# A change to a kernel

A Trainium2 kernel in Tile for eight cores. Each change is traced through the code before it is run; then its result is given, and at the end why.

## The inputs

From the reference program:

~~~python
D_MODEL = 1024
BATCH = 1
SEQ = 1024
DEPTH = 1
HEAD_DIM = 64
GRID_W = 64
NA_HEADS = 8
NA_KH_MAX = 8
NA_KW = 16
NA_QCB = NA_KW
NA_SPAN = 2 * NA_KW
SW_HEADS = 8
SW_KV_HEADS = 2
SW_WINDOW = 128
SW_BLOCK = 128
T5_BUCKETS = 32
T5_MAX_DIST = 128
FFN_HIDDEN = -(-8 * D_MODEL // (3 * 256)) * 256
A_W = NA_HEADS * HEAD_DIM
B_QW = SW_HEADS * HEAD_DIM
B_KVW = SW_KV_HEADS * HEAD_DIM
IN_WIDTHS = [A_W, A_W, A_W, B_QW, B_KVW, B_KVW, D_MODEL, D_MODEL]
IN_WIDTH = sum(IN_WIDTHS)
IN_SPLITS = list(np.cumsum(IN_WIDTHS)[:-1])
RMS_EPS = 1e-6
NEG_INF = -1e30
kernel_name = "hybrid_natten_swa_gated_encoder_block"
_drawn_inputs = setup_float32
def setup_float32(seed: int = 0) -> dict:
    key = jax.random.key(0)
    ks = jax.random.split(key, 18)
    f32 = jnp.float32
    def w(k, shape, fan_in):
        return jax.random.normal(k, shape, f32) * fan_in ** -0.5
    def gain(k, shape):
        return 1.0 + 0.05 * jax.random.normal(k, shape, f32)
    return {
        "x": jax.random.normal(ks[0], (BATCH, SEQ, D_MODEL), f32),
        "norm_mix": gain(ks[1], (DEPTH, D_MODEL)),
        "w_in": w(ks[2], (DEPTH, D_MODEL, IN_WIDTH), D_MODEL),
        "q_norm_a": gain(ks[3], (DEPTH, HEAD_DIM)),
        "k_norm_a": gain(ks[4], (DEPTH, HEAD_DIM)),
        "rpb_a": 0.1 * jax.random.normal(ks[5], (DEPTH, 2 * NA_KH_MAX - 1, 2 * NA_KW - 1, NA_HEADS), f32),
        "q_norm_b": gain(ks[6], (DEPTH, HEAD_DIM)),
        "k_norm_b": gain(ks[7], (DEPTH, HEAD_DIM)),
        "sink_b": 1.0 + 0.5 * jax.random.normal(ks[8], (DEPTH, SW_HEADS), f32),
        "t5_table": 0.1 * jax.random.normal(ks[9], (T5_BUCKETS, SW_HEADS), f32),
        "w_branch_a": w(ks[10], (DEPTH, A_W, D_MODEL), A_W),
        "w_branch_b": w(ks[11], (DEPTH, B_QW, D_MODEL), B_QW),
        "w_out": w(ks[12], (DEPTH, D_MODEL, D_MODEL), D_MODEL),
        "norm_ffn": gain(ks[13], (DEPTH, D_MODEL)),
        "w_gate": w(ks[14], (DEPTH, D_MODEL, FFN_HIDDEN), D_MODEL),
        "w_up": w(ks[15], (DEPTH, D_MODEL, FFN_HIDDEN), D_MODEL),
        "w_down": w(ks[16], (DEPTH, FFN_HIDDEN, D_MODEL), FFN_HIDDEN),
    }
def setup_float32(seed=0):
    import zlib
    import numpy as np
    out = dict(_drawn_inputs(seed))
    spreads = {}
    factors = {'norm_mix': 5.489,
     'q_norm_a': 8.0,
     'k_norm_a': 8.0,
     'rpb_a': 6.878,
     'q_norm_b': 8.0,
     'k_norm_b': 8.0,
     'sink_b': 8.0,
     't5_table': 8.0,
     'norm_ffn': 6.508}
    for name, (base, spread) in spreads.items():
        noise = np.random.default_rng([zlib.crc32(name.encode()), seed]).standard_normal(out[name].shape)
        drawn = base * np.exp(spread * noise) if base else spread * noise
        out[name] = __import__('jax').numpy.asarray(drawn.astype(out[name].dtype))
    for name, factor in factors.items():
        out[name] = (out[name] * factor).astype(out[name].dtype)
    return out
def setup_inputs():
    return {k: jnp.asarray(v).astype(jnp.bfloat16) for k, v in setup_float32(0).items()}
~~~

## The kernel

This version passes the check below. Lines that stand in the diff are not repeated here, as marked.

~~~python
import numpy as np
import ml_dtypes
import concourse.bass as bass
from concourse import mybir
BF = mybir.dt.bfloat16
F16 = mybir.dt.float16
F32 = mybir.dt.float32
AF = mybir.ActivationFunctionType
ALU = mybir.AluOpType
AX = mybir.AxisListType
ALL = ("core_a", "core_b", "hbm")
GROUPS = [list(range(8))]
NEG = -1e30
EPS = 1e-6
SPAN = [0, 8, 24, 32]
TYPE = [0, 1, 1, 2]
def input_shard_spec():
    return {
        "rpb_a": (None, None, None, ALL),
        "sink_b": (None, ALL),
        "t5_table": (None, ALL),
    }
def _t5_onehot():
    rel = np.arange(-128, 129)
    half, max_exact = 16, 8
    ret = (rel > 0).astype(np.int32) * half
    n = np.abs(rel)
    large = max_exact + (np.log(np.maximum(n, 1) / max_exact) / np.log(128 / max_exact) * (half - max_exact)).astype(np.int32)
    large = np.minimum(large, half - 1)
    bucket = ret + np.where(n < max_exact, n, large)
    oh = np.zeros((32, 512), np.float32)
    mask = np.full((1, 512), NEG, np.float32)
    for i, b in enumerate(bucket):
        oh[b, 127 + i] = 1.0
        mask[0, 127 + i] = 0.0
    return oh.astype(ml_dtypes.bfloat16), mask
def kernel(tc, ins, outs):
    nc = tc.nc
    pid = nc.partition_id()
    out = outs[0][0]
    x = ins["x"][0]
    w_in = ins["w_in"][0]
    onehot_np, mask_np = _t5_onehot()
    c_onehot = nc.inline_tensor(onehot_np, name="c_onehot")
# ... lines 45 to 158 stand in the diff
        for i in range(4):
            t_ = rp.tile([128, 2, 1024], BF, tag="ring", bufs=NRING, name="wab")
            nc.sync.dma_start(out=t_[0:64], in_=wba_v[:, 2 * i:2 * i + 2])
            nc.sync.dma_start(out=t_[64:128], in_=wbb_v[:, 2 * i:2 * i + 2])
# ... lines 163 to 203 stand in the diff
            nc.scalar.activation(sq[:], pj[:, 0:256], AF.Square)
# ... lines 205 to 332 stand in the diff
            junk = wp.tile([128, 1024], BF, tag="junk", bufs=1, name="junk")
            nc.scalar.activation(junk[:, 0:512], x2[:, hf * 512:(hf + 1) * 512], AF.Square, accum_out=ss2[:, hf:hf + 1])
# ... lines 335 to 379 stand in the diff
~~~

## The check

Each version is built for the chip and then run in the instruction-level simulator with its race detector on. The run must end, and the outputs must be finite and agree with the reference within bounds. A version can fail by a data race, a semaphore race, a deadlock, NaN or inf, wrong values, a read of memory that it has not written, or a refusal by the build. The simulator fills memory that was never written with NaN and refuses most reads of bytes that still belong to an earlier tile. Tile gives a tile its slot at its first write; tiles of one tag take their slots in the order in which the code first writes them, while other ready work may be reordered; a deadlock over slots is found when the kernel is built.

## Change 1, to the kernel above

~~~diff
--- before.py
+++ after.py
@@ -45,114 +45,106 @@
     c_mask = nc.inline_tensor(mask_np, name="c_mask")
     c_neg = nc.inline_tensor(np.full((16, 3 * 15 * 32), NEG, np.float32).astype(ml_dtypes.bfloat16), name="c_neg")
     c_ident = nc.inline_tensor(np.eye(128, dtype=np.float16), name="c_ident")
-    c_flip = nc.inline_tensor(np.eye(128)[::-1].astype(ml_dtypes.bfloat16), name="c_flip")
     sel_np = np.zeros((2, 64, 4, 2, 32), np.float32)
     for j in range(4):
         for r in range(2):
             for c in range(32):
                 sel_np[r, SPAN[j] + c, j, r, c] = 1.0
-    c_sel = nc.inline_tensor(sel_np.reshape(128, 256).astype(ml_dtypes.bfloat16), name="c_sel")
+    cb_np = np.concatenate([np.eye(128), np.eye(128)[::-1], sel_np.reshape(128, 256)], axis=1)
+    c_b = nc.inline_tensor(cb_np.astype(ml_dtypes.bfloat16), name="c_b")
     rskew = nc.dram_tensor("rskew", [3, 16, 15, 32], BF)
     tbrow = nc.dram_tensor("tbrow", [1, 512], BF)
     with tc.sbuf_pool(name="const", bufs=1) as cp, \
          tc.sbuf_pool(name="work", bufs=2) as wp, \
          tc.sbuf_pool(name="ring", bufs=1) as rp, \
          tc.psum_pool(name="ps", bufs=1) as pp:
-        def psA(dt=F32, shape=(128, 512)):
-            return pp.tile(list(shape), dt, tag="pa", bufs=3, name="pa")
-        def psB(dt=F32, shape=(128, 512)):
-            return pp.tile(list(shape), dt, tag="pb", bufs=3, name="pb")
-        def psC(dt=F32, shape=(128, 512)):
-            return pp.tile(list(shape), dt, tag="pc", bufs=2, name="pc")
+        def ps(tag, shape=(128, 512), dt=F32):
+            return pp.tile(list(shape), dt, tag=tag, bufs=2, name="ps_" + tag)
+        nc.scalar.preload_act_table_set("natural_log_exp_and_others")
+        cb = cp.tile([128, 512], BF, name="cb")
+        nc.scalar.dma_start(out=cb[:], in_=c_b[:, :])
+        identb, flip, sel = cb[:, 0:128], cb[:, 128:256], cb[:, 256:512].rearrange("p (j c) -> p j c", j=4)
         ident = cp.tile([128, 128], F16, name="ident")
         nc.scalar.dma_start(out=ident[:], in_=c_ident[:, :])
-        sel = cp.tile([128, 4, 64], BF, name="sel")
-        nc.scalar.dma_start(out=sel[:].rearrange("p j c -> p (j c)"), in_=c_sel[:, :])
         g_mix = cp.tile([128, 8], BF, name="g_mix")
         nc.scalar.dma_start(out=g_mix[:], in_=ins["norm_mix"][0].rearrange("(k p) -> p k", p=128))
-        rpb = ins["rpb_a"]
-        rt = rpb[0, 0:1, 0:1, 0:1]
-        nc.gpsimd.dma_start(out=rskew.ap().rearrange("a b c d -> (a b c d)").rearrange("(p f) -> p f", p=16), in_=c_neg[:, :])
-        def src(off, ap):
-            return bass.AP(tensor=rt.tensor, offset=rt.offset + off, ap=ap)
-        def dst(off, ap):
-            t = rskew.ap()
-            return bass.AP(tensor=t.tensor, offset=off, ap=ap)
-        TS = 16 * 480
-        nc.gpsimd.dma_start(out=dst(TS, [[481, 16], [32, 15], [1, 16]]), in_=src(7, [[0, 16], [31, 15], [1, 16]]))
-        nc.gpsimd.dma_start(out=dst(8 * 480, [[481, 8], [32, 15], [1, 16]]), in_=src(7, [[0, 8], [31, 15], [1, 16]]))
-        nc.gpsimd.dma_start(out=dst(2 * TS + 8, [[481, 9], [32, 15], [1, 16]]), in_=src(7, [[0, 9], [31, 15], [1, 16]]))
-        for c in range(8):
-            nc.gpsimd.dma_start(out=dst(c * 480, [[32, 15], [1, 16]]), in_=src(15 - c, [[31, 15], [1, 16]]))
-        for c in range(9, 16):
-            nc.gpsimd.dma_start(out=dst(2 * TS + c * 480 + 16, [[32, 15], [1, 16]]), in_=src(15 - c, [[31, 15], [1, 16]]))
-        xs = []
+        xs = [wp.tile([128, 1024], BF, tag="x", bufs=8, name="xt") for _ in range(8)]
+        wq = cp.tile([128, 8, 384], BF, tag="wq", name="wq")
+        wv = w_in.rearrange("(k p) c -> p k c", p=128)
         def load_x(t):
-            xt = wp.tile([128, 1024], BF, tag="x", bufs=4, name="xt")
-            nc.sync.dma_start(out=xt[:], in_=x[t * 128:(t + 1) * 128, :])
-            xs.append(xt)
-        wq = cp.tile([128, 8, 384], BF, name="wq")
-        wv = w_in.rearrange("(k p) c -> p k c", p=128)
-        load_x(0)
-        load_x(1)
+            nc.sync.dma_start(out=xs[t][:], in_=x[t * 128:(t + 1) * 128, :])
         kv = pid // 4
+        for t in range(3):
+            load_x(t)
         for i, off in ((0, pid * 64), (2, pid * 64 + 512), (1, pid * 64 + 1536), (3, kv * 64 + 2048), (4, kv * 64 + 2176), (5, pid * 64 + 1024)):
             nc.sync.dma_start(out=wq[:, :, i * 64:(i + 1) * 64], in_=wv[:, :, bass.ds(off, 64)])
-        for t in range(2, 8):
+        for t in range(3, 8):
             load_x(t)
-        eps1 = cp.tile([128, 1], F32, name="eps1")
-        nc.vector.memset(eps1[:], EPS)
-        eps64 = cp.tile([128, 1], F32, name="eps64")
-        nc.vector.memset(eps64[:], 64 * EPS)
-        gains = cp.tile([128, 2], BF, name="gains")
-        for i, (n, p0) in enumerate((("q_norm_a", 0), ("k_norm_a", 0), ("q_norm_b", 64), ("k_norm_b", 64))):
-            nc.scalar.dma_start(out=gains[p0:p0 + 64, i % 2:i % 2 + 1], in_=ins[n][0].rearrange("(p o) -> p o", o=1))
-        gain = cp.tile([128, 2], F32, name="gain")
-        nc.vector.tensor_copy(gain[:, 0:1], gains[:, 0:1])
-        nc.vector.tensor_scalar(out=gain[:, 1:2], in0=gains[:, 1:2], scalar1=8.0, scalar2=None, op0=ALU.mult)
-        g_ffn = cp.tile([128, 8], BF, name="g_ffn")
-        nc.scalar.dma_start(out=g_ffn[:], in_=ins["norm_ffn"][0].rearrange("(k p) -> p k", p=128))
-        sink = cp.tile([128, 1], BF, name="sink")
-        nc.scalar.dma_start(out=sink[:], in_=ins["sink_b"][0:1, 0:1].to_broadcast([128, 1]))
-        sinkf = cp.tile([128, 1], F32, name="sinkf")
-        nc.vector.tensor_copy(sinkf[:], sink[:])
+        x_own = cp.tile([128, 1024], BF, name="x_own")
+        nc.sync.dma_start(out=x_own[:], in_=x[bass.ds(pid * 128, 128), :])
         t5 = cp.tile([32, 1], BF, name="t5")
         nc.scalar.dma_start(out=t5[:], in_=ins["t5_table"][:, :])
         onehot = cp.tile([32, 512], BF, name="onehot")
         nc.scalar.dma_start(out=onehot[:], in_=c_onehot[:, :])
         mask = cp.tile([1, 512], F32, name="mask")
         nc.scalar.dma_start(out=mask[:], in_=c_mask[:, :])
-        bias_a = cp.tile([128, 2, 3, 384], BF, name="bias_a")
-        nc.gpsimd.memset(bias_a[:], NEG)
+        gains = cp.tile([128, 2], BF, name="gains")
+        for i, (n, p0) in enumerate((("q_norm_a", 0), ("k_norm_a", 0), ("q_norm_b", 64), ("k_norm_b", 64))):
+            nc.scalar.dma_start(out=gains[p0:p0 + 64, i % 2:i % 2 + 1], in_=ins[n][0].rearrange("(p o) -> p o", o=1))
+        sink = cp.tile([128, 1], BF, name="sink")
+        nc.scalar.dma_start(out=sink[:], in_=ins["sink_b"][0:1, 0:1].to_broadcast([128, 1]))
+        g_ffn = cp.tile([128, 8], BF, name="g_ffn")
+        nc.scalar.dma_start(out=g_ffn[:], in_=ins["norm_ffn"][0].rearrange("(k p) -> p k", p=128))
+        rt = ins["rpb_a"][0, 0:1, 0:1, 0:1]
+        nc.gpsimd.dma_start(out=rskew.ap().rearrange("a b c d -> (a b c d)").rearrange("(p f) -> p f", p=16), in_=c_neg[:, :])
+        def src(off, ap):
+            return bass.AP(tensor=rt.tensor, offset=rt.offset + off, ap=ap)
+        def dst(off, ap):
+            return bass.AP(tensor=rskew.ap().tensor, offset=off, ap=ap)
+        TS = 16 * 480
+        nc.gpsimd.dma_start(out=dst(TS, [[481, 16], [32, 15], [1, 16]]), in_=src(7, [[0, 16], [31, 15], [1, 16]]))
+        nc.gpsimd.dma_start(out=dst(8 * 480, [[481, 8], [32, 15], [1, 16]]), in_=src(7, [[0, 8], [31, 15], [1, 16]]))
+        nc.gpsimd.dma_start(out=dst(2 * TS + 8, [[481, 9], [32, 15], [1, 16]]), in_=src(7, [[0, 9], [31, 15], [1, 16]]))
+        nc.gpsimd.dma_start(out=dst(0, [[32, 15], [480, 8], [1, 16]]), in_=src(15, [[31, 15], [-1, 8], [1, 16]]))
+        nc.gpsimd.dma_start(out=dst(2 * TS + 9 * 480 + 16, [[32, 15], [480, 7], [1, 16]]), in_=src(6, [[31, 15], [-1, 7], [1, 16]]))
+        eps1 = cp.tile([128, 1], F32, name="eps1")
+        nc.vector.memset(eps1[:], EPS)
+        bias_r = cp.tile([128, 2, 3, 384], BF, tag="br", name="bias_r")
+        nc.vector.memset(bias_r[:], NEG)
+        gain = cp.tile([128, 2], F32, name="gain")
+        nc.vector.tensor_scalar(out=gain[:, 0:1], in0=gains[:, 0:1], scalar1=-1.0, scalar2=None, op0=ALU.mult)
+        nc.vector.tensor_scalar(out=gain[:, 1:2], in0=gains[:, 1:2], scalar1=8.0, scalar2=None, op0=ALU.mult)
+        nsink = cp.tile([128, 1], F32, name="nsink")
+        nc.vector.tensor_scalar(out=nsink[:], in0=sink[:], scalar1=-1.0, scalar2=None, op0=ALU.mult)
         for r in range(16):
             g, rs = r // 8, min(max(r - 4, 0), 8)
-            kr0 = 4 * g
-            c0 = (rs - kr0) * 32
+            c0 = (rs - 4 * g) * 32
             p0 = (r - 8 * g) * 16
-            nc.gpsimd.dma_start(out=bias_a[p0:p0 + 16, g, :, c0:c0 + 256],
+            nc.gpsimd.dma_start(out=bias_r[p0:p0 + 16, g, :, c0:c0 + 256],
                                 in_=dst((rs - r + 7) * 32, [[480, 16], [TS, 3], [1, 256]]))
-        tb_ps = psC()
+        bias_a = cp.tile([128, 2, 3, 384], BF, name="bias_a")
+        for g in range(2):
+            nc.gpsimd.tensor_scalar(out=bias_a[:, g], in0=bias_r[:, g], scalar1=-1.0, scalar2=None, op0=ALU.mult)
+        tb_ps = ps("o")
         nc.tensor.matmul(tb_ps[0:1, :], lhsT=t5[:], rhs=onehot[:], start=True, stop=True)
         tb_sb = cp.tile([1, 512], BF, name="tb_sb")
         nc.vector.tensor_tensor(out=tb_sb[:], in0=tb_ps[0:1, :], in1=mask[:], op=ALU.add)
         nc.scalar.dma_start(out=tbrow[:, :], in_=tb_sb[:])
         bias_f = cp.tile([128, 384], BF, name="bias_f")
-        tbt = tbrow.ap()
-        nc.scalar.dma_start(out=bias_f[:], in_=bass.AP(tensor=tbt.tensor, offset=0, ap=[[1, 128], [1, 384]]))
-        flip = cp.tile([128, 128], BF, name="flip")
-        nc.scalar.dma_start(out=flip[:], in_=c_flip[:, :])
-        bb_ps = psC()
-        nc.tensor.matmul(bb_ps[:, 0:384], lhsT=flip[:], rhs=bias_f[:], start=True, stop=True)
+        nc.scalar.dma_start(out=bias_f[:], in_=bass.AP(tensor=tbrow.ap().tensor, offset=0, ap=[[1, 128], [1, 384]]))
         bias_b = cp.tile([128, 384], BF, name="bias_b")
-        nc.vector.tensor_copy(bias_b[:], bb_ps[:, 0:384])
+        sb_mid = [cp.tile([128, 385], F32, name=f"sb_mid{i}") for i in range(3)]
+        sb_end = [cp.tile([128, 257], F32, name=f"sb_end{i}") for i in range(2)]
+        for s in sb_mid:
+            nc.gpsimd.tensor_copy(s[:, 384:385], nsink[:])
+        for s in sb_end:
+            nc.gpsimd.tensor_copy(s[:, 256:257], nsink[:])
         NRING = 22
         def ring(shape, src_ap, name):
             t_ = rp.tile(shape, BF, tag="ring", bufs=NRING, name=name)
             nc.sync.dma_start(out=t_[:], in_=src_ap)
             return t_
         wgate_in = [ring([128, 8, 256], wv[:, :, 2304 + h * 256:2304 + (h + 1) * 256], "wgi") for h in range(8)]
-        x_own = cp.tile([128, 1024], BF, name="x_own")
-        nc.sync.dma_start(out=x_own[:], in_=x[bass.ds(pid * 128, 128), :])
         wab = []
         wba_v = ins["w_branch_a"][0].rearrange("(h d) n -> d h n", d=64)
         wbb_v = ins["w_branch_b"][0].rearrange("(h d) n -> d h n", d=64)
@@ -163,41 +155,52 @@
             wab.append(t_)
         wo_v = ins["w_out"][0].rearrange("(k p) n -> p k n", p=128)
         wo = [ring([128, 2, 1024], wo_v[:, 2 * i:2 * i + 2], "wo") for i in range(4)]
-        ffn_w = []
         wg_v = ins["w_gate"][0].rearrange("(k p) n -> p k n", p=128)
         wu_v = ins["w_up"][0].rearrange("(k p) n -> p k n", p=128)
         wd_v = ins["w_down"][0].rearrange("(k p) n -> p k n", p=128)
+        ffn_w = []
         for j in range(11):
             gt = ring([128, 8, 256], wg_v[:, :, j * 256:(j + 1) * 256], "gt")
             ut = ring([128, 8, 256], wu_v[:, :, j * 256:(j + 1) * 256], "ut")
-            dt_ = ring([128, 2, 1024], wd_v[:, 2 * j:2 * j + 2, :], "dt_")
-            ffn_w.append((gt, ut, dt_))
+            ffn_w.append((gt, ut))
+        dn_w = []
+        for hf in range(2):
+            for i in range(0, 22, 4):
+                n = min(4, 22 - i)
+                dn_w.append(ring([128, n, 512], wd_v[:, i:i + n, hf * 512:(hf + 1) * 512], "dn"))
         wg16 = cp.tile([128, 8, 384], F16, name="wg16")
-        for i in range(6):
-            nc.vector.tensor_tensor(out=wg16[:, :, i * 64:(i + 1) * 64], in0=wq[:, :, i * 64:(i + 1) * 64],
-                                    in1=g_mix[:].unsqueeze(2).to_broadcast([128, 8, 64]), op=ALU.mult)
-        hT = cp.tile([128, 8, 8, 128], F16, tag="big", name="hT")
+        for k in range(8):
+            nc.vector.tensor_scalar(out=wg16[:, k], in0=wq[:, k], scalar1=g_mix[:, k:k + 1], scalar2=None, op0=ALU.mult)
+        hT = cp.tile([128, 8, 8, 128], BF, tag="big", name="hT")
         qT = cp.tile([128, 1024], F16, name="qT")
         kT = cp.tile([128, 1024], F16, name="kT")
         qv = qT[0:64].rearrange("p (g j r c) -> p g j r c", g=2, j=4, r=8)
+        kvw = kT[0:64].rearrange("p (r c) -> p r c", c=64)
         v_a = cp.tile([128, 4, 4, 64], BF, name="v_a")
         v_t = cp.tile([128, 8, 128], BF, name="v_t")
-        for t in range(8):
-            xt = xs[t]
+        stat = {}
+        def norm_stats(xt, name):
             junk = wp.tile([128, 1024], BF, tag="junk", bufs=1, name="junk")
             ss = wp.tile([128, 1], F32, tag="ss", bufs=4, name="ss")
             nc.scalar.activation(junk[:], xt[:], AF.Square, accum_out=ss[:])
-            rx = wp.tile([128, 1], F32, tag="rx", bufs=4, name="rx")
-            nc.scalar.activation(rx[:], ss[:], AF.Sqrt, bias=eps1[:], scale=1.0 / 1024)
-            nc.vector.reciprocal(rx[:], rx[:])
-            h = wp.tile([128, 1024], F16, tag="h", bufs=2, name="h")
-            nc.vector.tensor_scalar(out=h[:], in0=xt[:], scalar1=rx[:], scalar2=None, op0=ALU.mult)
-            tp = psB(F16, (128, 8, 128))
+            rx = wp.tile([128, 1], F32, tag="rx", bufs=10, name="rx")
+            nc.scalar.activation(rx[:], ss[:], AF.Ln, bias=eps1[:], scale=1.0 / 1024)
+            nc.scalar.activation(rx[:], rx[:], AF.Exp, scale=-0.5)
+            return ss, rx
+        def st_x(t):
+            ss, rx = norm_stats(xs[t], "x")
+            ev = wp.tile([128, 1], F32, tag="ev", bufs=4, name="ev")
+            nc.vector.tensor_scalar(out=ev[:], in0=ss[:], scalar1=64 * EPS / 1024, scalar2=64 * EPS * EPS, op0=ALU.mult, op1=ALU.add)
+            stat[t] = (rx, ev)
+            tp = ps("tp", (128, 8, 128), BF)
             for k in range(8):
-                nc.tensor.transpose(tp[:, k], h[:, k * 128:(k + 1) * 128], ident[:])
-            nc.vector.tensor_copy(hT[:, t, 0:4], tp[:, 0:4])
-            nc.scalar.copy(hT[:, t, 4:8], tp[:, 4:8])
-            pj = psA()
+                nc.tensor.transpose(tp[:, k], xs[t][:, k * 128:(k + 1) * 128], identb)
+            nc.vector.tensor_copy(hT[:, t, 0:5], tp[:, 0:5])
+            nc.scalar.copy(hT[:, t, 5:8], tp[:, 5:8])
+        qks = {}
+        def st_proj(t):
+            rx, ev = stat[t]
+            pj = ps("pj")
             for k in range(8):
                 nc.tensor.matmul(pj[:, 0:384], lhsT=hT[:, t, k], rhs=wg16[:, k], start=(k == 0), stop=(k == 7))
             sq = wp.tile([128, 256], F32, tag="sq", bufs=2, name="sq")
@@ -205,128 +208,174 @@
             sr = wp.tile([128, 4], F32, tag="sr", bufs=2, name="sr")
             nc.vector.tensor_reduce(out=sr[:], in_=sq[:].rearrange("p (h d) -> p h d", d=64), axis=AX.X, op=ALU.add)
             rr = wp.tile([128, 4], F32, tag="rr", bufs=2, name="rr")
-            nc.scalar.activation(rr[:], sr[:], AF.Sqrt, bias=eps64[:])
-            nc.vector.reciprocal(rr[:], rr[:])
-            qk = wp.tile([128, 256], F16, tag="qk", bufs=2, name="qk")
+            nc.scalar.activation(rr[:], sr[:], AF.Ln, bias=ev[:])
+            nc.scalar.activation(rr[:], rr[:], AF.Exp, scale=-0.5)
+            nc.scalar.activation(v_t[:, t], pj[:, 256:384], AF.Copy, scale=rx[:])
+            qk = wp.tile([128, 256], F16, tag="qk", bufs=3, name="qk")
             nc.vector.tensor_tensor(out=qk[:].rearrange("p (h d) -> p h d", d=64), in0=pj[:, 0:256].rearrange("p (h d) -> p h d", d=64),
                                     in1=rr[:].unsqueeze(2).to_broadcast([128, 4, 64]), op=ALU.mult)
-            nc.scalar.copy(v_t[:, t], pj[:, 256:384])
-            tq = psB(F16, (128, 2, 128))
+            qks[t] = qk
+        def st_qk(t):
+            qk = qks[t]
+            tq = ps("tp", (128, 2, 128), F16)
             nc.tensor.transpose(tq[:, 0], qk[:, 0:128], ident[:])
             nc.tensor.transpose(tq[:, 1], qk[:, 128:256], ident[:])
+            nc.vector.tensor_scalar(out=kT[:, t * 128:(t + 1) * 128], in0=tq[:, 1], scalar1=gain[:, 1:2], scalar2=None, op0=ALU.mult)
             nc.vector.tensor_scalar(out=qT[64:128, t * 128:(t + 1) * 128], in0=tq[64:128, 0], scalar1=gain[64:128, 0:1], scalar2=None, op0=ALU.mult)
             nc.vector.tensor_scalar(out=qv[:, t // 4, :, 2 * (t % 4):2 * (t % 4) + 2, :], in0=tq[0:64, 0].rearrange("p (r j c) -> p j r c", r=2, j=4),
                                     scalar1=gain[0:64, 0:1], scalar2=None, op0=ALU.mult)
-            nc.vector.tensor_scalar(out=kT[:, t * 128:(t + 1) * 128], in0=tq[:, 1], scalar1=gain[:, 1:2], scalar2=None, op0=ALU.mult)
             if t % 2 == 1:
                 G = t // 2
-                pv = psC()
+                pv = ps("o")
                 for j in range(4):
                     for r2 in range(2):
                         nc.tensor.matmul(pv[r2 * 64:(r2 + 1) * 64, j * 64:(j + 1) * 64], lhsT=sel[:, j], rhs=v_t[:, 2 * G + r2, 64:128],
                                          start=True, stop=True)
                 nc.scalar.copy(v_a[:, G], pv[:, 0:256].rearrange("p (j d) -> p j d", d=64))
-        OT = cp.tile([128, 8, 128], BF, name="OT")
+        OT = wp.tile([128, 8, 128], BF, tag="x", bufs=8, name="OT")
         OTf = OT[:].rearrange("p s t -> p (s t)")
-        def softmax_tail(s_ap, m, n, nkeys):
-            nm = wp.tile([128, 1], F32, tag="nm", bufs=4, name="nm")
-            nc.vector.tensor_scalar(out=nm[:], in0=m[:], scalar1=-1.0, scalar2=None, op0=ALU.mult)
+        blk = {}
+        def st_score(kind, n):
+            s_ps = ps("s")
+            m = wp.tile([128, 1], F32, tag="m", bufs=4, name="m")
+            if kind == "a":
+                g, j = n // 4, n % 4
+                nk = 352 if g == 0 else 384
+                ne = nk
+                nc.tensor.matmul(s_ps[:, 0:nk], lhsT=qT[0:64, n * 128:(n + 1) * 128],
+                                 rhs=kvw[:, 4 * g:4 * g + nk // 32, SPAN[j]:SPAN[j] + 32], start=True, stop=True)
+                s = wp.tile([128, 384], F32, tag="s", bufs=3, name="s")
+                bias, init = bias_a[:, g, TYPE[j], 0:nk], 1e30
+                vs = [v_a[0:min(128, nk - c * 128), g + c, j] for c in range(3)]
+            else:
+                lo, hi = max(0, n - 1), min(8, n + 2)
+                nk = (hi - lo) * 128
+                ne = nk + 1
+                b0 = (lo - n + 1) * 128
+                nc.tensor.matmul(s_ps[:, 0:nk], lhsT=qT[64:128, n * 128:(n + 1) * 128], rhs=kT[64:128, lo * 128:hi * 128], start=True, stop=True)
+                s = sb_end[n // 7] if n in (0, 7) else sb_mid[n % 3]
+                bias, init = bias_b[:, b0:b0 + nk], nsink[:]
+                vs = [v_t[:, lo + c, 0:64] for c in range(hi - lo)]
+            nc.vector.tensor_tensor_reduce(out=s[:, 0:nk], in0=s_ps[:, 0:nk], in1=bias, scale=1.0, scalar=init,
+                                           op0=ALU.add, op1=ALU.min, accum_out=m[:])
             p = wp.tile([128, 385], F16, tag="p", bufs=3, name="p")
             sm = wp.tile([128, 1], F32, tag="sm", bufs=4, name="sm")
-            nc.scalar.activation(p[:, 0:n], s_ap, AF.Exp, bias=nm[:], accum_out=sm[:])
+            nc.scalar.activation(p[:, 0:ne], s[:, 0:ne], AF.Exp, bias=m[:], scale=-1.0, accum_out=sm[:])
             rs = wp.tile([128, 1], F32, tag="rs", bufs=4, name="rs")
             nc.vector.reciprocal(rs[:], sm[:])
             pn = wp.tile([128, 384], F16, tag="pn", bufs=3, name="pn")
-            nc.vector.tensor_scalar(out=pn[:, 0:nkeys], in0=p[:, 0:nkeys], scalar1=rs[:], scalar2=0.5, op0=ALU.mult, op1=ALU.mult)
-            return pn
-        def transpose_p(pn, nk):
-            tp = psB(F16, (128, 3, 128))
-            nch = (nk + 127) // 128
-            for c in range(nch):
+            nc.vector.tensor_scalar(out=pn[:, 0:nk], in0=p[:, 0:nk], scalar1=rs[:], scalar2=None, op0=ALU.mult)
+            blk[kind, n] = [pn, nk, vs]
+        def st_pt(kind, n):
+            pn, nk, vs = blk[kind, n]
+            tp = ps("tp", (128, 3, 128), F16)
+            pT = wp.tile([128, 3, 128], F16, tag="pT", bufs=3, name="pT")
+            full, w = nk // 128, nk % 128
+            for c in range((nk + 127) // 128):
+                cw = min(128, nk - c * 128)
+                nc.tensor.transpose(tp[0:cw, c], pn[:, c * 128:c * 128 + cw], ident[:])
+            nc.scalar.copy(pT[:, 0:full], tp[:, 0:full])
+            if w:
+                nc.vector.tensor_copy(pT[0:w, full], tp[0:w, full])
+            blk[kind, n].append(pT)
+        o_of = {}
+        def st_o(kind, n):
+            pn, nk, vs, pT = blk[kind, n]
+            h = n // 4
+            if n % 4 == 0:
+                o_of[kind] = ps("o")
+            o = o_of[kind][0:64] if kind == "a" else o_of[kind][64:128]
+            for c, v in enumerate(vs):
                 w = min(128, nk - c * 128)
-                nc.tensor.transpose(tp[0:w, c], pn[:, c * 128:c * 128 + w], ident[:])
-            pT = wp.tile([128, 3, 128], F16, tag="pT", bufs=3, name="pT")
-            full = nk // 128
-            nc.vector.tensor_copy(pT[:, 0:full], tp[:, 0:full])
-            if nk % 128:
-                w = nk % 128
-                nc.vector.tensor_copy(pT[0:w, full], tp[0:w, full])
-            return pT
-        kvw = kT[0:64].rearrange("p (r c) -> p r c", c=64)
-        for g in range(2):
-            nk = 352 if g == 0 else 384
-            o_ps = psC()
-            for j in range(4):
-                s_ps = psA()
-                nc.tensor.matmul(s_ps[:, 0:nk], lhsT=qT[0:64, (g * 4 + j) * 128:(g * 4 + j + 1) * 128],
-                                 rhs=kvw[:, 4 * g:4 * g + nk // 32, SPAN[j]:SPAN[j] + 32], start=True, stop=True)
-                s = wp.tile([128, 384], F32, tag="s", bufs=3, name="s")
-                m = wp.tile([128, 1], F32, tag="m", bufs=4, name="m")
-                nc.vector.tensor_tensor_reduce(out=s[:, 0:nk], in0=s_ps[:, 0:nk], in1=bias_a[:, g, TYPE[j], 0:nk], scale=1.0,
-                                               scalar=NEG, op0=ALU.add, op1=ALU.max, accum_out=m[:])
-                pn = softmax_tail(s[:, 0:nk], m, nk, nk)
-                pT = transpose_p(pn, nk)
-                for c in range(3):
-                    w = min(128, nk - c * 128)
-                    nc.tensor.matmul(o_ps[0:64, j * 128:(j + 1) * 128], lhsT=v_a[0:w, g + c, j], rhs=pT[0:w, c],
-                                     start=(c == 0), stop=(c == 2))
-            nc.vector.tensor_copy(OTf[0:64, g * 512:(g + 1) * 512].rearrange("p (r j c) -> p j r c", r=8, j=4),
-                                  o_ps[0:64].rearrange("p (j r c) -> p j r c", j=4, r=8))
-        for half in range(2):
-            o_ps = psC()
-            for b in range(4):
-                n = half * 4 + b
-                lo, hi = max(0, n - 1), min(8, n + 2)
-                nk = (hi - lo) * 128
-                b0 = (lo - n + 1) * 128
-                s_ps = psA()
-                nc.tensor.matmul(s_ps[:, 0:nk], lhsT=qT[64:128, n * 128:(n + 1) * 128], rhs=kT[64:128, lo * 128:hi * 128], start=True, stop=True)
-                s = wp.tile([128, 385], F32, tag="sb", bufs=3, name="sb")
-                m = wp.tile([128, 1], F32, tag="m", bufs=4, name="m")
-                nc.vector.tensor_tensor_reduce(out=s[:, 0:nk], in0=s_ps[:, 0:nk], in1=bias_b[:, b0:b0 + nk], scale=1.0,
-                                               scalar=sinkf[:], op0=ALU.add, op1=ALU.max, accum_out=m[:])
-                nc.vector.tensor_copy(s[:, nk:nk + 1], sinkf[:])
-                pn = softmax_tail(s[:, 0:nk + 1], m, nk + 1, nk)
-                pT = transpose_p(pn, nk)
-                for c in range(hi - lo):
-                    nc.tensor.matmul(o_ps[64:128, b * 128:(b + 1) * 128], lhsT=v_t[:, lo + c, 0:64], rhs=pT[:, c],
-                                     start=(c == 0), stop=(c == hi - lo - 1))
-            nc.vector.tensor_copy(OTf[64:128, half * 512:(half + 1) * 512], o_ps[64:128])
-        hTo = cp.tile([128, 8, 128], BF, name="hTo")
-        nc.vector.tensor_tensor(out=hTo[:], in0=hT[:, bass.ds(pid, 1)].rearrange("p o k t -> p (o k) t"),
-                                in1=g_mix[:].unsqueeze(2).to_broadcast([128, 8, 128]), op=ALU.mult)
-        tg = cp.tile([128, 16, 128], F16, name="tg")
-        for q4 in range(4):
-            gp = psA(F32, (128, 4, 128))
-            for i in range(4):
-                c = q4 * 4 + i
-                for k in range(8):
-                    nc.tensor.matmul(gp[:, i], lhsT=wgate_in[c // 2][:, k, (c % 2) * 128:(c % 2) * 128 + 128], rhs=hTo[:, k], start=(k == 0), stop=(k == 7))
-            nc.scalar.activation(tg[:, q4 * 4:(q4 + 1) * 4], gp[:], AF.Tanh, scale=0.5)
-        orecv = cp.tile([128, 8, 128], BF, name="orecv")
+                nc.tensor.matmul(o[:, (n % 4) * 128:(n % 4 + 1) * 128], lhsT=v, rhs=pT[0:w, c], start=(c == 0), stop=(c == len(vs) - 1))
+            if n % 4 == 3:
+                if kind == "a":
+                    nc.vector.tensor_copy(OTf[0:64, h * 512:(h + 1) * 512].rearrange("p (r j c) -> p j r c", r=8, j=4),
+                                          o.rearrange("p (j r c) -> p j r c", j=4, r=8))
+                else:
+                    nc.scalar.copy(OTf[64:128, h * 512:(h + 1) * 512], o)
+        hTo = wp.tile([128, 8, 128], BF, tag="x", bufs=8, name="hTo")
+        eg = cp.tile([128, 16, 128], F32, name="eg")
+        gp_of = {}
+        def st_own():
+            _, rx = norm_stats(x_own, "own")
+            ho = wp.tile([128, 1024], F16, tag="x", bufs=8, name="ho")
+            nc.gpsimd.tensor_scalar(out=ho[:], in0=x_own[:], scalar1=rx[:], scalar2=None, op0=ALU.mult)
+            tp = ps("tp", (128, 8, 128), F16)
+            for k in range(8):
+                nc.tensor.transpose(tp[:, k], ho[:, k * 128:(k + 1) * 128], ident[:])
+            nc.vector.tensor_tensor(out=hTo[:], in0=tp[:], in1=g_mix[:].unsqueeze(2).to_broadcast([128, 8, 128]), op=ALU.mult)
+        def st_gate(c):
+            if c % 4 == 0:
+                gp_of[0] = ps("pj", (128, 4, 128))
+            for k in range(8):
+                nc.tensor.matmul(gp_of[0][:, c % 4], lhsT=wgate_in[c // 2][:, k, (c % 2) * 128:(c % 2) * 128 + 128], rhs=hTo[:, k], start=(k == 0), stop=(k == 7))
+            if c % 4 == 3:
+                nc.scalar.activation(eg[:, c - 3:c + 1], gp_of[0][:], AF.Exp, scale=-1.0)
+                nc.gpsimd.tensor_scalar(out=eg[:, c - 3:c + 1], in0=eg[:, c - 3:c + 1], scalar1=1.0, scalar2=None, op0=ALU.add)
+                nc.vector.reciprocal(eg[:, c - 3:c + 1], eg[:, c - 3:c + 1])
+        queue = []
+        done = [0, 0]
+        def push(kind, n):
+            queue.append((kind, n))
+            st_score(kind, n)
+            if len(queue) >= 2:
+                st_pt(*queue[-2])
+            if len(queue) >= 3:
+                st_o(*queue[-3])
+        st_x(0)
+        for t in range(1, 8):
+            st_x(t)
+            st_proj(t - 1)
+            if t == 2:
+                bb_ps = ps("o")
+                nc.tensor.matmul(bb_ps[:, 0:384], lhsT=flip, rhs=bias_f[:], start=True, stop=True)
+                nc.vector.tensor_scalar(out=bias_b[:], in0=bb_ps[:, 0:384], scalar1=-1.0, scalar2=None, op0=ALU.mult)
+            if t >= 2:
+                st_qk(t - 2)
+            if t >= 4:
+                push("b", t - 4)
+        st_own()
+        st_proj(7)
+        st_qk(6)
+        push("a", 0)
+        st_gate(0)
+        push("a", 1)
+        st_qk(7)
+        order = [("a", 2), ("a", 3), ("b", 4), ("b", 5), ("b", 6), ("b", 7), ("a", 4), ("a", 5), ("a", 6), ("a", 7)]
+        for i, (kd, n) in enumerate(order):
+            st_gate(i + 1)
+            push(kd, n)
+        st_pt(*queue[-1])
+        st_o(*queue[-2])
+        st_gate(11)
+        st_o(*queue[-1])
+        for c in range(12, 16):
+            st_gate(c)
+        orecv = wp.tile([128, 8, 128], BF, tag="x", bufs=8, name="orecv")
         with tc.collective(replica_groups=GROUPS, shared_outs=[orecv[:]], sems=1) as cc:
             (recv,) = cc.sems
             inc = cc.remote_dma_broadcast_einops(orecv[:], OT[:], remote_sem=recv, rearrange="R p S t -> S p R t")
             cc.wait_inc(recv, inc, acquire=[orecv[:]])
-        yT = cp.tile([128, 8, 128], BF, name="yT")
+        yT = wp.tile([128, 8, 128], BF, tag="x", bufs=8, name="yT")
+        f = lambda a: a.rearrange("p i t -> p (i t)")
         for hf in range(2):
-            pa_ = psA(F32, (128, 4, 128))
-            pb_ = psB(F32, (128, 4, 128))
+            pa_ = ps("pj", (128, 4, 128))
+            pb_ = ps("s", (128, 4, 128))
             for i in range(4):
                 c = hf * 4 + i
                 for r in range(8):
                     nc.tensor.matmul(pa_[:, i], lhsT=wab[r // 2][0:64, r % 2, c * 128:(c + 1) * 128], rhs=orecv[0:64, r], start=(r == 0), stop=(r == 7))
                     nc.tensor.matmul(pb_[:, i], lhsT=wab[r // 2][64:128, r % 2, c * 128:(c + 1) * 128], rhs=orecv[64:128, r], start=(r == 0), stop=(r == 7))
-            ya = wp.tile([128, 4, 128], F32, tag="ya", bufs=2, name="ya")
-            yb = wp.tile([128, 4, 128], F32, tag="yb", bufs=2, name="yb")
-            f = lambda a: a.rearrange("p i t -> p (i t)")
-            nc.vector.scalar_tensor_tensor(out=f(ya[:]), in0=f(tg[:, hf * 4:hf * 4 + 4]), scalar=1.0, in1=f(pa_[:]), op0=ALU.add, op1=ALU.mult)
-            nc.vector.scalar_tensor_tensor(out=f(yb[:]), in0=f(tg[:, 8 + hf * 4:12 + hf * 4]), scalar=1.0, in1=f(pb_[:]), op0=ALU.add, op1=ALU.mult)
+            ya = wp.tile([128, 4, 128], F32, tag="ya", bufs=1, name="ya")
+            yb = wp.tile([128, 4, 128], F32, tag="yb", bufs=1, name="yb")
+            nc.vector.tensor_tensor(out=f(ya[:]), in0=f(pa_[:]), in1=f(eg[:, hf * 4:hf * 4 + 4]), op=ALU.mult)
+            nc.vector.tensor_tensor(out=f(yb[:]), in0=f(pb_[:]), in1=f(eg[:, 8 + hf * 4:12 + hf * 4]), op=ALU.mult)
             nc.vector.tensor_tensor(out=f(yT[:, hf * 4:hf * 4 + 4]), in0=f(ya[:]), in1=f(yb[:]), op=ALU.add)
-        x2 = cp.tile([128, 1024], F32, name="x2")
+        x2 = cp.tile([128, 1024], F32, tag="br", name="x2")
         ss2 = cp.tile([128, 2], F32, name="ss2")
         for hf in range(2):
-            po = psC()
+            po = ps("o")
             for k in range(8):
                 nc.tensor.matmul(po[:], lhsT=yT[:, k], rhs=wo[k // 2][:, k % 2, hf * 512:(hf + 1) * 512], start=(k == 0), stop=(k == 7))
             nc.vector.tensor_tensor(out=x2[:, hf * 512:(hf + 1) * 512], in0=po[:], in1=x_own[:, hf * 512:(hf + 1) * 512], op=ALU.add)
@@ -335,45 +384,35 @@
         s2 = cp.tile([128, 1], F32, name="s2")
         nc.vector.tensor_tensor(out=s2[:], in0=ss2[:, 0:1], in1=ss2[:, 1:2], op=ALU.add)
         r2 = cp.tile([128, 1], F32, name="r2")
-        nc.scalar.activation(r2[:], s2[:], AF.Sqrt, bias=eps1[:], scale=1.0 / 1024)
-        nc.vector.reciprocal(r2[:], r2[:])
-        h2 = cp.tile([128, 1024], F16, name="h2")
+        nc.scalar.activation(r2[:], s2[:], AF.Ln, bias=eps1[:], scale=1.0 / 1024)
+        nc.scalar.activation(r2[:], r2[:], AF.Exp, scale=-0.5)
+        h2 = wp.tile([128, 1024], F16, tag="x", bufs=8, name="h2")
         nc.vector.tensor_scalar(out=h2[:], in0=x2[:], scalar1=r2[:], scalar2=None, op0=ALU.mult)
-        tp = psB(F16, (128, 8, 128))
+        tp = ps("tp", (128, 8, 128), F16)
         for k in range(8):
             nc.tensor.transpose(tp[:, k], h2[:, k * 128:(k + 1) * 128], ident[:])
-        h2T = cp.tile([128, 8, 128], BF, name="h2T")
+        h2T = wp.tile([128, 8, 128], BF, tag="x", bufs=8, name="h2T")
         nc.vector.tensor_tensor(out=h2T[:], in0=tp[:], in1=g_ffn[:].unsqueeze(2).to_broadcast([128, 8, 128]), op=ALU.mult)
-        acc = [psC(), psC()]
-        us = []
-        def gate_up(j):
-            gt, ut, _ = ffn_w[j]
-            ps = psA(F32, (128, 4, 128))
-            for wi, wt in enumerate((gt, ut)):
+        us = cp.tile([128, 22, 128], BF, tag="wq", name="us")
+        for j in range(11):
+            pg = ps("pj" if j % 2 else "s", (128, 4, 128))
+            for wi, wt in enumerate(ffn_w[j]):
                 for i in range(2):
                     for k in range(8):
-                        nc.tensor.matmul(ps[:, wi * 2 + i], lhsT=wt[:, k, i * 128:(i + 1) * 128], rhs=h2T[:, k], start=(k == 0), stop=(k == 7))
+                        nc.tensor.matmul(pg[:, wi * 2 + i], lhsT=wt[:, k, i * 128:(i + 1) * 128], rhs=h2T[:, k], start=(k == 0), stop=(k == 7))
             sl = wp.tile([128, 2, 128], F32, tag="sl", bufs=2, name="sl")
-            nc.scalar.activation(sl[:], ps[:, 0:2], AF.Silu)
-            u = wp.tile([128, 2, 128], BF, tag="u", bufs=3, name="u")
-            nc.vector.tensor_tensor(out=u[:], in0=ps[:, 2:4], in1=sl[:], op=ALU.mult)
-            us.append(u)
-        def down(j):
-            for i in range(2):
-                for hf in range(2):
-                    nc.tensor.matmul(acc[hf][:], lhsT=us[j][:, i], rhs=ffn_w[j][2][:, i, hf * 512:(hf + 1) * 512],
-                                     start=(j == 0 and i == 0), stop=(j == 10 and i == 1))
-        for j in range(11):
-            gate_up(j)
-            if j:
-                down(j - 1)
-        down(10)
-        res = cp.tile([128, 1024], BF, name="res")
+            nc.scalar.activation(sl[:], pg[:, 0:2], AF.Silu)
+            nc.vector.tensor_tensor(out=us[:, 2 * j:2 * j + 2], in0=pg[:, 2:4], in1=sl[:], op=ALU.mult)
+        every2 = cp.tile([128, 2, 8, 512], BF, tag="big", name="every2")
         for hf in range(2):
-            nc.vector.tensor_tensor(out=res[:, hf * 512:(hf + 1) * 512], in0=acc[hf][:], in1=x2[:, hf * 512:(hf + 1) * 512], op=ALU.add)
-        every = cp.tile([128, 8, 1024], BF, tag="big", name="every")
-        with tc.collective(replica_groups=GROUPS, shared_outs=[every[:]], sems=1) as cc:
-            (recv,) = cc.sems
-            inc = cc.remote_dma_broadcast_einops(every[:], res[:], remote_sem=recv, repeat="R p f -> S p R f")
-            cc.wait_inc(recv, inc, acquire=[every[:]])
-        nc.scalar.dma_start(out=out.rearrange("(r p) f -> p r f", p=128), in_=every[:])
+            acc = ps("o")
+            for i in range(22):
+                nc.tensor.matmul(acc[:], lhsT=us[:, i], rhs=dn_w[hf * 6 + i // 4][:, i % 4], start=(i == 0), stop=(i == 21))
+            res = cp.tile([128, 512], BF, name=f"res{hf}")
+            nc.vector.tensor_tensor(out=res[:], in0=acc[:], in1=x2[:, hf * 512:(hf + 1) * 512], op=ALU.add)
+            every = every2[:, hf]
+            with tc.collective(replica_groups=GROUPS, shared_outs=[every], sems=1) as cc:
+                (recv,) = cc.sems
+                inc = cc.remote_dma_broadcast_einops(every, res[:], remote_sem=recv, repeat="R p f -> S p R f")
+                cc.wait_inc(recv, inc, acquire=[every])
+            nc.scalar.dma_start(out=out.rearrange("(r p) f -> p r f", p=128)[:, :, hf * 512:(hf + 1) * 512], in_=every)
~~~

### Trace

1. The hunks, in order.
- Constants: `c_b` [128, 512] bf16 replaces `c_flip`/`c_sel`; views `identb`, `flip`, `sel`. PSUM tags become `tp`, `pj`, `s`, `o`, two slots each. An activation-table preload is added.
- Loads: `xs` is eight tiles of tag `x`; 15 `rskew` DMAs become two; `bias_r` (tag `br`) is negated into `bias_a`; `nsink`, `sb_mid`, `sb_end` are new.
- Ring: `dt_` becomes twelve `dn` tiles.
- Stages: `hT` holds raw x in bf16; normalisation moves into `ev`, `rr` and the `v_t` scale; scores are negated; attention is software-pipelined by `push`.
- Gates: `eg` replaces `tg`; `hTo` comes from `x_own`.
- Tail: `x` slots serve `OT`, `hTo`, `ho`, `orecv`, `yT`, `h2`, `h2T`; `us` takes tag `wq`, `x2` tag `br`; the output collective is split into two halves of `every2`.

2. Constants. 128 + 128 + 256 = 512 columns match `cb`. `sel[:, j]` is 64 columns at 256 + 64j, as before. `cb` is written by DMA before any use.

3. PSUM size. Four tags of two slots are 8 banks. `tp` as (128, 8, 128) bf16 is 2048 bytes, one bank; so is (128, 4, 128) fp32. It fits exactly.

4. Can tag `o` deadlock? First writes in order before the tail: `tb_ps`, `bb_ps` (t=2), pv0 (t=3), pv1 (t=5), o_b for b0 (t=6, by `st_o(*queue[-3])`), pv2 (t=7), pv3 (`st_qk(7)`), o_a (push a2), o_b (push b6), o_a (push a6). The first o_b closes at push a1, where `st_o` runs for b3, before pv3. While it is open only pv2 is taken, and that is evacuated at once. The o_a of a0..a3 closes at push b5 and the next o_b opens at b6. That one closes at a5 and the last o_a opens at a6. At most two are live and no holder waits for a later tile. Closed.

5. Tag `pj`: st_proj(7) precedes gate 0; each `gp_of[0]` collects four gates and is read at `c % 4 == 3`. Gates 0, 1..10, 11, 12..15 cover all 16. Each gate's eight matmuls form a finished group before the next `start`, so clearing the bank's bits harms no open group. `pa_` and `pb_` remain in different banks.

6. Are keys and values written before the scores? b0 at t=4 needs `kT` tiles 0 and 1; st_qk(2) has been traced. b3 at t=7 needs tile 4; st_qk(5) is done. a0 reads 11 rows of 64, tokens 0..703, tiles 0..5; st_qk(6) is done. Its `v_a` groups 0..2 need tile 5, done. b6 and a4 need tile 7; st_qk(7) precedes a2. `v_t[:, lo + c]` comes from st_proj, earlier still. Closed.

7. Tag `x`: after the eight `xs` the first writes are `ho`, `hTo`, `OT`, `orecv`, `yT`, `h2`, `h2T`: seven tiles of 2048 bytes for eight slots freed by `st_x`. The `tile()` call for `OT` stands earlier, but its slot comes at first write. The peers' writes into `orecv` go through `shared_outs`, as for any collective. No cycle.

8. Small rotations: `rx` has 10 slots for 9 tiles. `ev` lives one stage. `qk` has 3 slots and at most 2 or 3 live. `pn` and `pT` live one push. `sb_mid[n % 3]` is reused for n = 1..6 with tracked accesses; column 384 is written once by GpSimd from `nsink` and never overwritten, since `s[:, 0:nk]` stops at 384. The end tiles have nk = 256 and ne = 257, the width of `sb_end`.

9. Negated softmax. The q gain is −gain, `bias_a` and `bias_b` are negated, so s' = −S. `op1=ALU.min` from 1e30 or −sink gives m = −max. `activation(..., bias=m[:], scale=-1.0)` gives exp(S − max), the sink column included: −(−sink) + m. Masked entries are about +1e30, giving exp(−1e30) = 0. Correct and finite.

10. Normalisation. With pj unscaled, rx·pj / sqrt(rx²·Σ + 64·EPS) = pj / sqrt(Σ + 64·EPS·(ss/1024 + EPS)). `ev` is exactly ss·64·EPS/1024 + 64·EPS². V is scaled by `rx`. Inverse roots are exp(−0.5·ln), with positive arguments. The lost 0.5 in `pn` goes with the tanh gate; now 1/(1+exp(−g)), with logits of spread about 5.5, far from fp32 overflow.

11. Is `scalar1=g_mix[:, k:k + 1]` in bf16 legal? The Trainium skill's VectorE page says a [P, 1] operand may be read at its own dtype, bf16 included, so the operand suits the hardware; a stricter builder check would be unseen. Mixed bf16 × fp16 operands already occur as `v_a` with `pT`. GpSimd's new operands (`bias_r`, `ho`, `eg`, `nsink` among them) are all in SBUF.

12. `rskew`. The first merged DMA sends c·480 + 32i + k from 15 − c + 31i + k, c = 0..7, equal to the old loop. The second starts at c = 9 with source 6 − (c − 9), lowest 0. The largest source index is 15 + 434 + 15 = 464, the last of 15·31. Each destination element is named once. The step of −1 is on a DRAM source, middle dimension; the Trainium skill does not say that a DMA refuses this.

13. Ring: 8 + 4 + 4 + 22 + 12 = 50 tiles of at most 4096 bytes. Tiles 39..50 (`dn`) need tiles 17..28, which are `gt`/`ut` of j = 0..5, read before `down` begins. `dn_w[hf * 6 + i // 4][:, i % 4]`: i = 21 gives tile 5, index 1, inside the two-wide tile. `us` chunk 2j+i matches the hidden row. No cycle.

14. Space. Removing `h`, half of `ya`/`yb`, `OT`, `orecv` and others from their own space outweighs four more `x` slots, `eg` and `sb_*`: constants about 72 KB, work about 41 KB, ring 90,112 bytes, near 203,000 of 212,992, taken as a rough limit. Aliases: `us` 5632 ≤ `wq` 6144; `x2` 4096 ≤ `bias_r` 4608; `every2` 16384 = `hT`. `bias_r`, `wq` and `hT` have their last readers before those writes.

15. Two output collectives. Do they meet on bytes? `every2[:, 0]` and `every2[:, 1]` are disjoint; the out DMA of one half reads only its own half after `cc.wait_inc(recv, inc, acquire=[every])`. Each context takes its own `sems=1`. Could a fast peer's second increment meet the first wait? Only if both contexts received one semaphore without a handshake; no printed line shows that. `res0` and `res1` are separate tiles, so the first send's source is not overwritten.

16. Act table: the preloaded set has exp and ln, the rest being filler; Silu brings its own load. No fault follows.

17. Weighing: no certain fault was found. The riskiest new access is the second collective into half of `every2` while the first half may be in flight, closed by disjoint slices and a wait per context. Behind it stand the bf16 pointer scalar and the negative DRAM step, as possible refusals. The forecast is that the version passes.

Verdict before the run: it passes the check (chance of passing: 80 in 100).

### Result

The version passed the check.

## Why change 1 passed

A near version was refused by the build:

~~~text
ValueError: Not enough space for pool "ring" with 88 kb per partition, max_allocated=0 in MemoryType.SB. There was 53.6875 kb per partition left
Pool allocated at kernel.py:68
~~~

From that version to this one (the hunks that bear on the fault; one other is left out):

~~~diff
--- before.py
+++ after.py
@@ -70,5 +70,5 @@
         nc.scalar.dma_start(out=g_mix[:], in_=ins["norm_mix"][0].rearrange("(k p) -> p k", p=128))
         xs = [wp.tile([128, 1024], BF, tag="x", bufs=8, name="xt") for _ in range(8)]
-        wq = cp.tile([128, 8, 384], BF, name="wq")
+        wq = cp.tile([128, 8, 384], BF, tag="wq", name="wq")
         wv = w_in.rearrange("(k p) c -> p k c", p=128)
         def load_x(t):
@@ -110,5 +110,5 @@
         eps1 = cp.tile([128, 1], F32, name="eps1")
         nc.vector.memset(eps1[:], EPS)
-        bias_r = cp.tile([128, 2, 3, 384], BF, name="bias_r")
+        bias_r = cp.tile([128, 2, 3, 384], BF, tag="br", name="bias_r")
         nc.vector.memset(bias_r[:], NEG)
         gain = cp.tile([128, 2], F32, name="gain")
@@ -172,5 +172,5 @@
         for k in range(8):
             nc.vector.tensor_scalar(out=wg16[:, k], in0=wq[:, k], scalar1=g_mix[:, k:k + 1], scalar2=None, op0=ALU.mult)
-        hT = cp.tile([128, 8, 8, 128], BF, name="hT")
+        hT = cp.tile([128, 8, 8, 128], BF, tag="big", name="hT")
         qT = cp.tile([128, 1024], F16, name="qT")
         kT = cp.tile([128, 1024], F16, name="kT")
@@ -233,5 +233,5 @@
                                          start=True, stop=True)
                 nc.scalar.copy(v_a[:, G], pv[:, 0:256].rearrange("p (j d) -> p j d", d=64))
-        OT = cp.tile([128, 8, 128], BF, name="OT")
+        OT = wp.tile([128, 8, 128], BF, tag="x", bufs=8, name="OT")
         OTf = OT[:].rearrange("p s t -> p (s t)")
         blk = {}
@@ -295,10 +295,10 @@
                 else:
                     nc.scalar.copy(OTf[64:128, h * 512:(h + 1) * 512], o)
-        hTo = cp.tile([128, 8, 128], BF, name="hTo")
+        hTo = wp.tile([128, 8, 128], BF, tag="x", bufs=8, name="hTo")
         eg = cp.tile([128, 16, 128], F32, name="eg")
         gp_of = {}
         def st_own():
             _, rx = norm_stats(x_own, "own")
-            ho = cp.tile([128, 1024], F16, name="ho")
+            ho = wp.tile([128, 1024], F16, tag="x", bufs=8, name="ho")
             nc.gpsimd.tensor_scalar(out=ho[:], in0=x_own[:], scalar1=rx[:], scalar2=None, op0=ALU.mult)
             tp = ps("tp", (128, 8, 128), F16)
@@ -352,10 +353,10 @@
         for c in range(12, 16):
             st_gate(c)
-        orecv = cp.tile([128, 8, 128], BF, name="orecv")
+        orecv = wp.tile([128, 8, 128], BF, tag="x", bufs=8, name="orecv")
         with tc.collective(replica_groups=GROUPS, shared_outs=[orecv[:]], sems=1) as cc:
             (recv,) = cc.sems
             inc = cc.remote_dma_broadcast_einops(orecv[:], OT[:], remote_sem=recv, rearrange="R p S t -> S p R t")
             cc.wait_inc(recv, inc, acquire=[orecv[:]])
-        yT = cp.tile([128, 8, 128], BF, name="yT")
+        yT = wp.tile([128, 8, 128], BF, tag="x", bufs=8, name="yT")
         f = lambda a: a.rearrange("p i t -> p (i t)")
         for hf in range(2):
@@ -367,10 +368,10 @@
                     nc.tensor.matmul(pa_[:, i], lhsT=wab[r // 2][0:64, r % 2, c * 128:(c + 1) * 128], rhs=orecv[0:64, r], start=(r == 0), stop=(r == 7))
                     nc.tensor.matmul(pb_[:, i], lhsT=wab[r // 2][64:128, r % 2, c * 128:(c + 1) * 128], rhs=orecv[64:128, r], start=(r == 0), stop=(r == 7))
-            ya = wp.tile([128, 4, 128], F32, tag="ya", bufs=2, name="ya")
-            yb = wp.tile([128, 4, 128], F32, tag="yb", bufs=2, name="yb")
-            nc.vector.tensor_tensor(out=f(ya[:]), in0=f(pa_[:]), in1=f(eg[:, hf * 4:hf * 4 + 4]), op=ALU.divide)
-            nc.vector.tensor_tensor(out=f(yb[:]), in0=f(pb_[:]), in1=f(eg[:, 8 + hf * 4:12 + hf * 4]), op=ALU.divide)
+            ya = wp.tile([128, 4, 128], F32, tag="ya", bufs=1, name="ya")
+            yb = wp.tile([128, 4, 128], F32, tag="yb", bufs=1, name="yb")
+            nc.vector.tensor_tensor(out=f(ya[:]), in0=f(pa_[:]), in1=f(eg[:, hf * 4:hf * 4 + 4]), op=ALU.mult)
+            nc.vector.tensor_tensor(out=f(yb[:]), in0=f(pb_[:]), in1=f(eg[:, 8 + hf * 4:12 + hf * 4]), op=ALU.mult)
             nc.vector.tensor_tensor(out=f(yT[:, hf * 4:hf * 4 + 4]), in0=f(ya[:]), in1=f(yb[:]), op=ALU.add)
-        x2 = cp.tile([128, 1024], F32, name="x2")
+        x2 = cp.tile([128, 1024], F32, tag="br", name="x2")
         ss2 = cp.tile([128, 2], F32, name="ss2")
         for hf in range(2):
@@ -386,12 +387,12 @@
         nc.scalar.activation(r2[:], s2[:], AF.Ln, bias=eps1[:], scale=1.0 / 1024)
         nc.scalar.activation(r2[:], r2[:], AF.Exp, scale=-0.5)
-        h2 = cp.tile([128, 1024], F16, name="h2")
+        h2 = wp.tile([128, 1024], F16, tag="x", bufs=8, name="h2")
         nc.vector.tensor_scalar(out=h2[:], in0=x2[:], scalar1=r2[:], scalar2=None, op0=ALU.mult)
         tp = ps("tp", (128, 8, 128), F16)
         for k in range(8):
             nc.tensor.transpose(tp[:, k], h2[:, k * 128:(k + 1) * 128], ident[:])
-        h2T = cp.tile([128, 8, 128], BF, name="h2T")
+        h2T = wp.tile([128, 8, 128], BF, tag="x", bufs=8, name="h2T")
         nc.vector.tensor_tensor(out=h2T[:], in0=tp[:], in1=g_ffn[:].unsqueeze(2).to_broadcast([128, 8, 128]), op=ALU.mult)
-        us = []
+        us = cp.tile([128, 22, 128], BF, tag="wq", name="us")
         for j in range(11):
             pg = ps("pj" if j % 2 else "s", (128, 4, 128))
@@ -402,17 +403,16 @@
             sl = wp.tile([128, 2, 128], F32, tag="sl", bufs=2, name="sl")
             nc.scalar.activation(sl[:], pg[:, 0:2], AF.Silu)
-            u = cp.tile([128, 2, 128], BF, name=f"u{j}")
-            nc.vector.tensor_tensor(out=u[:], in0=pg[:, 2:4], in1=sl[:], op=ALU.mult)
-            us.append(u)
+            nc.vector.tensor_tensor(out=us[:, 2 * j:2 * j + 2], in0=pg[:, 2:4], in1=sl[:], op=ALU.mult)
+        every2 = cp.tile([128, 2, 8, 512], BF, tag="big", name="every2")
         for hf in range(2):
             acc = ps("o")
             for i in range(22):
-                nc.tensor.matmul(acc[:], lhsT=us[i // 2][:, i % 2], rhs=dn_w[hf * 6 + i // 4][:, i % 4], start=(i == 0), stop=(i == 21))
+                nc.tensor.matmul(acc[:], lhsT=us[:, i], rhs=dn_w[hf * 6 + i // 4][:, i % 4], start=(i == 0), stop=(i == 21))
             res = cp.tile([128, 512], BF, name=f"res{hf}")
             nc.vector.tensor_tensor(out=res[:], in0=acc[:], in1=x2[:, hf * 512:(hf + 1) * 512], op=ALU.add)
-            every = cp.tile([128, 8, 512], BF, name=f"every{hf}")
-            with tc.collective(replica_groups=GROUPS, shared_outs=[every[:]], sems=1) as cc:
+            every = every2[:, hf]
+            with tc.collective(replica_groups=GROUPS, shared_outs=[every], sems=1) as cc:
                 (recv,) = cc.sems
-                inc = cc.remote_dma_broadcast_einops(every[:], res[:], remote_sem=recv, repeat="R p f -> S p R f")
-                cc.wait_inc(recv, inc, acquire=[every[:]])
-            nc.scalar.dma_start(out=out.rearrange("(r p) f -> p r f", p=128)[:, :, hf * 512:(hf + 1) * 512], in_=every[:])
+                inc = cc.remote_dma_broadcast_einops(every, res[:], remote_sem=recv, repeat="R p f -> S p R f")
+                cc.wait_inc(recv, inc, acquire=[every])
+            nc.scalar.dma_start(out=out.rearrange("(r p) f -> p r f", p=128)[:, :, hf * 512:(hf + 1) * 512], in_=every)
~~~

The place most likely to break is SBUF space. The ring pool wants 22 slots of 4096 bytes, 90,112 bytes or the message's 88 kb. The near version had 53.6875 kb left, so it was 34.3125 kb short. The rule, from the message, is that the pool must fit whole in what remains.

The lines that differ put late tiles into dead early ones:
- `tag="big"` gives `every2` the bytes of `hT`, sparing two `every` tiles, 16,384 bytes.
- Seven tiles of 2048 bytes (`OT`, `hTo`, `ho`, `orecv`, `yT`, `h2`, `h2T`) take tag `x`, 14,336.
- `tag="wq"` takes `us` in place of eleven `u` tiles, 5632.
- `tag="br"` takes `x2`, 4096.
- `ya` and `yb` drop to one buffer, 4096.

Together that is 44,544 bytes, 43.5 kb, which covers the shortfall and leaves 9.1875 kb. Allocation padding is ignored. By this arithmetic losing either of the first two alone would refuse the build again (not run).

The sharing is sound in the code: the last readers of `hT`, `wq` and `bias_r` come before the second tile's first write, and seven later tiles meet eight `x` slots already read by `st_x` and its transposes. A simulator pass does not prove the chip.

The trace in hindsight. Step 14 decided it: "near 203,000 of 212,992" agrees with the roughly 203,400 bytes that 9.1875 kb of room under a limit of about 212,800 gives, and it also checked the aliases by size and last reader. The pass settles for the build the doubts of steps 11 and 12, the bf16 `scalar1=g_mix[:, k:k + 1]` and the step of -1 on the DRAM source, and step 3's exact fit of eight banks. Step 15 rested on an unseen detail, how the two collectives get their semaphores; the run found no race there. Step 16 relied on an unprinted table load for Silu.

To carry over. When a change enlarges several SBUF tiles beside a large ring pool, add up the pools in bytes and count shared tags once. For each shared tag, check that the earlier tile's last reader does not wait for the later tile's first write.
